# A change to a kernel

A Trainium2 kernel in raw Bass. Each change is traced through the code before it is run; then its result is given, and at the end why.

## The inputs

From the reference program:

~~~python
D_MODEL = 1024
BATCH = 1
SEQ = 256
DEPTH = 2
GRID_W = 64
CTX_LEN = 256
HEAD_DIM = 64
EPS = 1e-6
NEG = -1e30
FOURIER_WIDTH = D_MODEL // 2
FOURIER_GROUPS = 4
FOURIER_GROUP_CH = FOURIER_WIDTH // FOURIER_GROUPS
WIN_Q_HEADS = (D_MODEL // 2) // HEAD_DIM
WIN_KV_HEADS = 2
WIN_RADIUS = 128
WIN_BLOCK = 128
EV_IN_WIDTH = FOURIER_WIDTH + (WIN_Q_HEADS + 2 * WIN_KV_HEADS) * HEAD_DIM
EV_OUT_WIDTH = FOURIER_WIDTH + WIN_Q_HEADS * HEAD_DIM
NA_HEADS = D_MODEL // HEAD_DIM
NA_KH = 8
NA_KW = 16
ROPE_THETA = 10000.0
ROPE_FREQS = HEAD_DIM // 4
D_FF = ((8 * D_MODEL // 3 + 255) // 256) * 256
N_EVEN = (DEPTH + 1) // 2
N_ODD = DEPTH // 2
DEPTH_2 = 1
N_META = 16
D_HY = 512
HY_GROUPS = 8
HY_SHORT = 3
HY_EMB = 33
HY_BANDS = (HY_EMB - 1) // 2
HY_FFN = 64
HY_TARGET = 1e-2
HY_DECAY_HI = 0.3
HY_DECAY_LO = 1.5
D_RG = 1024
RG_HEADS = 8
RG_HEAD_DIM = D_RG // RG_HEADS
RG_CONV = 4
RG_C = 8.0
PEER_HEADS = 8
N_KEYS = 128
N_EXPERTS = N_KEYS * N_KEYS
D_KEY = 256
def setup_inputs(seed=0):
    out = dict(first_inputs(seed))
    for name, value in second_inputs(seed + 1).items():
        if name != "x":
            out[name + "_2"] = value
    return out
def setup_inputs(seed=0):
    import zlib
    import numpy as np
    out = dict(_drawn_inputs(seed))
    spreads = {}
    factors = {'norm1_g': 5.924,
     'norm2_g': 3.662,
     'ev_q_norm': 8.0,
     'ev_k_norm': 8.0,
     'ev_sink': 8.0,
     'od_q_norm': 8.0,
     'od_k_norm': 8.0,
     'od_rel_bias': 8.0,
     'g_final_2': 24.985,
     'b_gate_2': 54.832,
     'hy_freq_2': 37.477,
     'rg_gate_b_2': 200.0,
     'g_ffn_2': 200.0,
     'meta_2': 8.0,
     'g_mix_2': 8.0,
     'hy_conv_b_2': 8.0,
     'hy_w1_2': 2.699,
     'hy_b1_2': 2.699,
     'hy_w2_2': 2.814,
     'hy_b2_2': 3.702,
     'hy_w3_2': 2.704,
     'hy_b3_2': 3.581,
     'rg_conv_b_2': 64.0,
     'rg_gate_w_2': 18.192,
     'rg_lambda_2': 60.672}
    for name, (base, spread) in spreads.items():
        noise = np.random.default_rng([zlib.crc32(name.encode()), seed]).standard_normal(out[name].shape)
        drawn = base * np.exp(spread * noise) if base else spread * noise
        out[name] = __import__('jax').numpy.asarray(drawn.astype(out[name].dtype))
    for name, factor in factors.items():
        out[name] = (out[name] * factor).astype(out[name].dtype)
    return out
~~~

## The kernel

This version passes the check below. Parts that the changes do not touch are left out, as marked.

~~~python
from contextlib import ExitStack
import numpy as np
import concourse.bass as bass
from concourse import mybir
F32 = mybir.dt.float32
F32R = mybir.dt.float32r
U32 = mybir.dt.uint32
ALU = mybir.AluOpType
ACT = mybir.ActivationFunctionType
AX = mybir.AxisListType.X
P = 128
D = 1024
DC = D // P
L = 256
C = 256
T = L + C
# ... lines 17 to 35 left out
RING = 6
PARTS = 3
# ... lines 38 to 43 left out
STREAM = [("ada0a", 16), ("ev_in", 10), ("ada0b", 32), ("ada1a", 16), ("ev_out", 8), ("ffn_gu0", 2 * FC), ("ffn_d0", FC),
          ("od_in", 24), ("ada1b", 32), ("od_out", 8), ("ffn_gu1", 2 * FC), ("ffn_d1", FC),
          ("w_in2a", 16), ("rg_gate0", 2), ("w_in2b", 12), ("w_in2c", 6), ("rg_gate1", 2), ("w_in2d", 10), ("rg_out", 8),
          ("hy_out", 4), ("w_out2", 8), ("wq", 16), ("peer0", AHEAD), ("peer", 2 * KEYS - AHEAD)]
SLOT = {}
_at = 0
for _n, _c in STREAM:
# ... lines 51 to 57 stand in the diff
for _name, _c in STREAM:
    _k = _name in SPLIT
    ORD[_name] = _n[_k]
    for _i in range(_c):
        KIND.append((_k, _n[_k], _name, _i))
        _n[_k] += 1
TILES = [("ev_in", 10), ("ev_out", 8), ("ffn_gu0", 2 * FC), ("ffn_d0", 8), ("od_in", 24), ("od_out", 8),
         ("ffn_gu1", 2 * FC), ("ffn_d1", 8), ("w_in2a", 16), ("rg_gate0", 16), ("w_in2b", 12),
         ("w_in2c", 6), ("rg_gate1", 16), ("w_in2d", 10), ("rg_out", 8), ("hy_out", 8), ("w_out2", 8), ("wq", 16), ("peer0", AHEAD)]
TILE = {}
_at = 0
for _n, _c in TILES:
    TILE[_n] = _at
# ... lines 71 to 74 left out
MIX = [(_n, _j) for _n in ("w_in2a", "w_in2b", "w_in2c", "w_in2d") for _j in range(dict(TILES)[_n])]
# ... lines 76 to 84 left out
P0 = 12288
SQ0 = 20480
R0 = 26624
SQ10, R10 = 24576, 25600
DFTE0 = 29184
# ... lines 90 to 95 stand in the diff
SMALL0 = 42496
PR0 = 0
NP0 = 9792
N0 = 11968
# ... lines 100 to 150 left out
ATT = [dict(pairs=4, qt=4), dict(pairs=8, qt=2)]
UNITS = 32
PAIRS = UNITS // 2
def ada_strip(k, half):
    return (2 * k + k // 4 % 2) % 4 ^ half
def build(nc, t, out):
    with ExitStack() as ctx:
        small_zone = ctx.enter_context(nc.sbuf_tensor("small_zone", [P, NSMALL], F32))
        ring = ctx.enter_context(nc.sbuf_tensor("weight_ring", [P, RING * 1024], F32))
        with nc.sbuf_tensor("main_zone", [P, TAIL0], F32) as main_zone:
            with nc.sbuf_tensor("tail_zone", [P, SMALL0 - TAIL0], F32) as tail_zone:
                pass
        with nc.sbuf_tensor("residual_place", [P, H0], F32):
            with nc.sbuf_tensor("act_parts", [P, 2 * DC * T], F32R) as act_parts:
# ... lines 165 to 170 stand in the diff
                    with nc.sbuf_tensor("mix_w_parts0", [P, 2048], F32R) as mix_w_parts0:
                        with nc.sbuf_tensor("filter_place", [P, PARTB0 - PARTA0 - 2048], F32):
                            with nc.sbuf_tensor("mix_w_parts2", [P, 2048], F32R) as mix_w_parts2:
                                with nc.sbuf_tensor("residual_rows_place", [P, PARTC0 - PARTB0 - 2048], F32):
                                    with nc.sbuf_tensor("merge_rows", [P, DC * L], F32) as merge_rows:
                                        pass
                                    with nc.sbuf_tensor("mix_w_parts1", [P, 2048], F32R) as mix_w_parts1:
                                        pass
        ctx.enter_context(nc.sbuf_tensor("gates_place", [P, TAIL0], F32))
        n2_parts = ctx.enter_context(nc.sbuf_tensor("n2_parts", [P, 2 * DC * L], F32R))
        w_parts = ctx.enter_context(nc.sbuf_tensor("w_parts", [P, PARTS * 2 * 1024], F32R))
        a_parts = ctx.enter_context(nc.sbuf_tensor("a_parts", [P, 3 * 2 * L], F32R))
# ... lines 183 to 189 stand in the diff
        wp = [w_parts[:, r * 2048:(r + 1) * 2048].rearrange("p (h n) -> p h n", h=2) for r in range(PARTS)]
        ap_ = a_parts[:, :].rearrange("p (r h n) -> p r h n", r=3, h=2)
        bank = [ctx.enter_context(nc.psum_tensor(f"bank{i}", [P, 512], F32)) for i in range(8)]
        def sem(name):
            return ctx.enter_context(nc.semaphore(name))
        def view(at, *dims, parts=P):
            n = int(np.prod(dims))
            if at >= SMALL0:
                v = small_zone[0:parts, at - SMALL0:at - SMALL0 + n]
            elif at >= TAIL0:
                assert at + n <= SMALL0
                v = tail_zone[0:parts, at - TAIL0:at - TAIL0 + n]
            else:
                assert at + n <= TAIL0
                v = main_zone[0:parts, at:at + n]
            if len(dims) == 2:
                return v.rearrange("p (a b) -> p a b", a=dims[0])
            if len(dims) == 3:
                return v.rearrange("p (a b c) -> p a b c", a=dims[0], b=dims[1])
            if len(dims) == 4:
                return v.rearrange("p (a b c d) -> p a b c d", a=dims[0], b=dims[1], c=dims[2])
            return v
        def small(name):
            return view(SMALL0 + SM[name], dict(SMALLS)[name])
# ... lines 214 to 216 left out
        landed = [sem(f"weights_landed{r}") for r in range(RING)]
# ... lines 218 to 240 left out
        tile_ready = sem("tile_ready")
# ... lines 242 to 246 left out
        f2_copied = sem("fourier_tokens_copied")
        ada_rows = sem("ada_rows_ready")
# ... lines 249 to 263 left out
        scores_read = sem("scores_read")
        rowmax_ready = sem("rowmax_ready")
        exp_ready = sem("exp_ready")
        rsum_ready = sem("rsum_reciprocal_ready")
        probs_ready = sem("probs_ready")
# ... lines 269 to 274 stand in the diff
        pool_chain = sem("pool_chain")
        hres_ready = sem("second_residual_ready")
        vx_ready = sem("hyena_product_ready")
        ut_ready = sem("hyena_input_transposed")
        ut_copied = sem("hyena_input_copied")
# ... lines 280 to 322 left out
        parts_begun = sem("expert_blocks_begun")
        w_hi = sem("weight_high_parts")
# ... lines 325 to 330 left out
        ev_used = sem("expert_activations_used")
        acc_ready = sem("expert_sum_ready")
        ysq_ready = sem("final_squares_ready")
        yvar_ready = sem("final_var_ready")
# ... lines 335 to 340 stand in the diff
        N2 = view(N20, DC, L)
        raw = view(P0, DC, T)
        gate_act = view(COS0, 2, T)
        TERMS = ((0, 0), (0, 1), (1, 0))
# ... lines 345 to 347 left out
        cond = view(CS_0, DC, CONDW)
        ada_cols = [bank[7][:, 0:32], bank[7][:, 0:96], bank[7][:, 0:64]]
        ada_sums = [view(R0 + 1024, 2, 512), view(R0 + 1024, 2, 512), view(SQ10, 2, 512)]
        ADA_BANKS = [(0, 1), (6, 7), (6, 7)]
# ... lines 352 to 358 stand in the diff
            dict(src=HR[:, :, META:LT], n=L, out=N2, sq=view(SQB0, DC, L), gain="gffn"),
        ]
        BEFORE = {1: "ev_out", 2: "ffn_d0", 3: "od_out", 5: "w_out2"}
        def squared(k, c):
# ... lines 363 to 365 left out
        projections = [view(P0, 10, T), view(P0, 24, T)]
        V = [view(R0, 4, 1, P), view(V10, 4, 8, P)]
        MIXC = [4, 0]
# ... lines 369 to 371 left out
        bias = [[view(BIAS0 + (2 * qt + g) * 8 * L, 8, L) for g in range(2)] for qt in range(QT)]
# ... lines 373 to 375 left out
        CHUNKS = [[(4 + j, T, j // 4, SQ0 + j * T, R0 + j * T) for j in range(5)],
                  [(j, [L, T][j // 8], 2 + j // 8, SQ10 + j % 2 * T, R10 + j % 2 * T) for j in range(16)]]
        def keys_of(l, qt):
            return T if l == 1 or qt < QT else C
        def pairs(l):
            return [(pair, qt) for pair in range(ATT[l]["pairs"]) for qt in range(ATT[l]["qt"])]
        def head(half):
            return slice(64 * half, 64 * half + 64)
        def evacuated(eng, name, count):
            eng.wait_ge(tile_free, TILE[name] + count)
# ... lines 386 to 391 left out
        def _(sp):
            def load(s):
                sp.dma_start(ring[:, (s % RING) * 1024:(s % RING + 1) * 1024], t["stream"][s, :, :]).then_inc(landed[s % RING], 16)
            for s in range(RING):
                load(s)
            def release(s):
# ... lines 398 to 405 stand in the diff
            s = RING
            while s < NSLOTS:
                sem_, v = release(s)
                run = 1
                while s + run < NSLOTS and release(s + run) == (sem_, v + run):
                    run += 1
                if run < 2 * RING:
# ... lines 413 to 415 left out
                    continue
                with sp.Fori(0, run // RING) as i:
                    for j in range(RING):
                        sp.wait_ge(sem_, i * RING + (v + j))
                        src = t["stream"][bass.ds(i * RING + (s + j), 1), :, :].rearrange("a p n -> p (a n)")
                        r = (s + j) % RING
                        sp.dma_start(ring[:, r * 1024:(r + 1) * 1024], src).then_inc(landed[r], 16)
                s += run // RING * RING
# ... lines 424 to 428 left out
        def _(pe):
            def weights(s, i=None):
                v = 16 * (s // RING + 1)
                pe.wait_ge(landed[s % RING], v if i is None else i * 16 + v)
                return ring[:, (s % RING) * 1024:(s % RING + 1) * 1024].rearrange("p (k m) -> p k m", k=8)
            def bank_of(n, i=None):
                if n >= LB:
                    pe.wait_ge(tile_free, n - LB + 1 if i is None else i * RING + (n - LB + 1))
                return bank[n % LB]
            def project(name, count, rhs, w, start=0, until=None, normed_by=None):
                s0, n0 = SLOT[name], TILE[name]
                def tile(j, i=None):
                    wb = weights(s0 + j, i)
                    o = bank_of(n0 + j, i)
                    for k in range(DC):
                        if j == 0 and normed_by is not None:
                            pe.wait_ge(normed, DC * normed_by + k + 1)
                        mm = pe.matmul(o[:, 0:w], wb[:, k, :], rhs[:, k, :], start=(k == 0), stop=(k == DC - 1))
                        if k == 0:
                            mm.then_inc(blocks_used, 1)
                    mm.then_inc(tile_ready, 1)
# ... lines 450 to 463 left out
            def packed(name, tiles, chunks, rhs, w):
                for m in range(tiles):
                    o = bank_of(TILE[name] + m)
                    for k in range(chunks):
                        b = m * chunks + k
                        if b % 8 == 0:
                            wb = weights(SLOT[name] + b // 8)
# ... lines 471 to 473 left out
                    mm.then_inc(tile_ready, 1)
            def ada(phase, name, b, row, first, last):
                wb = weights(SLOT[name] + b).rearrange("p k m -> p (k m)")
# ... lines 477 to 484 left out
                if last and k == DC - 1:
                    mm.then_inc(ada_rows, 1)
            def ada_turn(phase):
                nj = [2, 6, 4][phase]
                pe.wait_ge(ada_rows_copied, 2 * (phase + 1))
                o = ada_cols[phase].rearrange("p (j m s) -> p j m s", m=DC, s=2)
                for m in range(DC):
                    mm = pe.matmul(o[:, :, m, :], ada_sums[phase][:, m // 4, m % 4 * P:(m % 4 + 1) * P],
                                   small("pick")[:, 0:2 * nj], start=True, stop=True)
                mm.then_inc(ada_ready, 1)
# ... lines 495 to 498 left out
            def norm(k):
                d = norms[k]
                w = d["n"] // 4
                for c in range(DC):
                    pe.wait_ge(squares_ready, squared(k, c))
                    for j in range(4):
                        mm = pe.matmul(bank[6][32 * j:32 * j + 32, 0:w], ones[:, 0:32], d["sq"][:, c, j * w:(j + 1) * w],
                                       start=(c == 0), stop=(c == DC - 1))
                mm.then_inc(sumsq_ready, 1)
            def spread_rstd(k):
                w = norms[k]["n"] // 4
                pe.wait_ge(rstd_ready, k + 1)
                for j in range(4):
                    mm = pe.matmul(bank[5][:, j * w:(j + 1) * w], small("strip")[:, j:j + 1].broadcast_to([P, P]),
                                   rstd[:, 0:w], start=True, stop=True)
                mm.then_inc(rstd_spread, 1)
            def project_and_sum(name, rhs, w, k, phase=None):
                for m in range(DC):
                    project(name, DC, rhs, w, m, m + 1)
                    if m == 0 and phase is not None:
                        ada_turn(phase)
                norm(k)
                spread_rstd(k)
            def fourier():
# ... lines 523 to 530 left out
                for u in range(8):
# ... lines 532 to 536 left out
                    def second(u):
                        g, s = u // 2, u % 2
                        pe.wait_ge(f1_copied, u + 1)
                        if u >= 2:
                            pe.wait_ge(f2_copied, u - 1)
# ... lines 542 to 558 left out
                pe.wait_ge(f2_copied, 8)
# ... lines 560 to 581 left out
            def attention(l):
# ... lines 583 to 587 left out
                def scores(i):
                    pair, qt = us[i]
# ... lines 590 to 605 left out
                def values(i):
                    pair, qt = us[i]
                    pe.wait_ge(pt_copied, 2 * (u0 + i) + 2)
                    if i >= 2:
                        pe.wait_ge(o_copied, u0 + i - 1)
# ... lines 611 to 625 left out
                pe.wait_ge(o_copied, u0 + PAIRS)
            def split_block(n, i=None, parts=None):
                pe.wait_ge(w_lo, n + 1 if i is None else i * RING + (n + 1))
                return (fwp if parts is None else parts)[n % PARTS].rearrange("p h (k m) -> p h k m", k=DC)
            def split_tile(name, j, w, k_norm, i=None):
                wb = split_block(ORD[name] + j, i)
                o = bank_of(TILE[name] + j, i)
                for k in range(DC):
                    if j == 0:
                        pe.wait_ge(normed, DC * k_norm + k + 1)
                    for n, (hw, hx) in enumerate(TERMS):
                        mm = pe.matmul(o[:, 0:w], wb[:, hw, k, :], fin[:, hx, k, 0:w],
                                       start=(k == 0 and n == 0), stop=(k == DC - 1 and n == 2))
                        if k == 0 and n == 0:
                            mm.then_inc(parts_begun, 1)
                mm.then_inc(tile_ready, 1)
            def gate_up(l, w):
                name = f"ffn_gu{l}"
                rounds = 2 * FC // RING
                with pe.Fori(0, rounds) as i:
                    for j in range(RING):
                        split_tile(name, j, w, 2 * l + 1, i)
                for j in range(rounds * RING, 2 * FC):
                    split_tile(name, j, w, 2 * l + 1)
            def down(l, w):
                evacuated(pe, f"ffn_gu{l}", 2 * FC)
                name = f"ffn_d{l}"
                for m in range(DC):
                    o = bank_of(TILE[name] + m)
                    for k in range(FC):
                        b = m * FC + k
                        if b % 8 == 0:
                            wb = split_block(ORD[name] + b // 8)
                        for n, (hw, hx) in enumerate(TERMS):
                            mm = pe.matmul(o[:, 0:w], wb[:, hw, b % 8, :], fhid[:, hx, k, 0:w],
                                           start=(k == 0 and n == 0), stop=(k == FC - 1 and n == 2))
                            if b % 8 == 0 and n == 0:
                                mm.then_inc(parts_begun, 1)
                    mm.then_inc(tile_ready, 1)
                if l == 0:
                    norm(2)
                    spread_rstd(2)
            pe.wait_ge(params_in, 32)
            pe.wait_ge(cond_ready, 1)
            for b in range(16):
                ada(0, "ada0a", b, b // DC, b // DC == 0, b // DC == 1)
                if b == 7:
                    norm(0)
            ada_turn(0)
            spread_rstd(0)
            for j in range(10):
                split_tile("ev_in", j, T, 0)
                if j >= 5:
                    qk_sum(0, j - 5)
# ... lines 680 to 686 stand in the diff
                split_tile("od_in", j, L if j < 8 else T, 2)
                if 1 <= j <= 16:
                    qk_sum(1, j - 1)
            for j in range(8):
                v_turn(1, j)
            attention(1)
            project_and_sum("od_out", H[:, :, 0:L], L, 3, 2)
            gate_up(1, L)
            down(1, L)
            norm(4)
            spread_rstd(4)
# ... lines 698 to 704 left out
            def rg_gates(d):
                pe.wait_ge(xc_ready, d + 1)
                name = f"rg_gate{d}"
                for m in range(16):
                    o = bank_of(TILE[name] + m)
                    if m % 8 == 0:
                        wb = weights(SLOT[name] + m // 8)
                    xc = view(XC0, RC, LT)[:, m % 8, :]
                    for h in range(2):
                        a, b = h * LT // 2, (h + 1) * LT // 2
                        mm = pe.matmul(o[:, a:b], wb[:, m % 8, :], xc[:, a:b], start=True, stop=True)
                        if h == 0 and m % 8 == 0:
                            mm.then_inc(blocks_used, 1)
                    mm.then_inc(tile_ready, 1)
            def dft(n):
                kind, f = n // 3, n % 3
                src = [ut, ut, ks[:, 0], ks[:, 1]][kind]
# ... lines 722 to 725 left out
                for tt in range(3):
                    mm = pe.matmul(bank[4 + k % 2][:, :], table[0:TTW[tt], tt, f * P:(f + 1) * P],
                                   src[0:TTW[tt], tt, :], start=(tt == 0), stop=(tt == 2))
                mm.then_inc(dft_ready, 1)
            def mix_first():
                wb = [split_block(ORD["w_in2a"] + j, None, mwp) for j in range(2)]
                o = [bank_of(TILE["w_in2a"] + j) for j in range(2)]
                for k in range(DC):
                    pe.wait_ge(normed, DC * 4 + k + 1)
                    for j in range(2):
                        for n, (hw, hx) in enumerate(TERMS):
                            mm = pe.matmul(o[j][:, 0:LT], wb[j][:, hw, k, :], n0p[:, hx, k, :],
                                           start=(k == 0 and n == 0), stop=(k == DC - 1 and n == 2))
                            if n == 0 and (j, k) in ((0, 0), (1, DC - 1)):
                                mm.then_inc(parts_begun, 1)
                        if k == DC - 1:
                            mm.then_inc(tile_ready, 1)
            def mix(a, b):
                for name, j in MIX[a:b]:
                    wb = split_block(ORD[name] + j, None, mwp)
                    o = bank_of(TILE[name] + j)
                    for k in range(DC):
                        for n, (hw, hx) in enumerate(TERMS):
                            mm = pe.matmul(o[:, 0:LT], wb[:, hw, k, :], n0p[:, hx, k, :],
                                           start=(k == 0 and n == 0), stop=(k == DC - 1 and n == 2))
                            if k == 0 and n == 0:
                                mm.then_inc(parts_begun, 1)
                    mm.then_inc(tile_ready, 1)
# ... lines 754 to 863 left out
            def up(e, b, i=None):
                pe.wait_ge(w_lo, B + b + 1 if i is None else i * RING + (B + b + 1))
                w = wp[(B + b) % PARTS].rearrange("p h (k m) -> p h k m", k=DC)
                for k in range(DC):
                    for n, (hw, hx) in enumerate(TERMS):
                        mm = pe.matmul(bank[e % 3][:, 0:L], w[:, hw, k, :], n2p[:, hx, k, :],
                                       start=(k == 0 and n == 0), stop=(k == DC - 1 and n == 2))
                        if k == 0 and n == 0:
                            mm.then_inc(parts_begun, 1)
                mm.then_inc(eu_ready, 1)
            def spread(e, b, i=None, last=False):
                pe.wait_ge(ea_ready, e + 1 if i is None else i * 3 + (e + 1))
                pe.wait_ge(w_lo, B + b + 1 if i is None else i * RING + (B + b + 1))
                for n in range(4):
                    for m, (ha, hw) in enumerate(TERMS):
# ... lines 879 to 881 left out
                        if n == 0 and m == 0:
                            mm.then_inc(parts_begun, 1)
# ... lines 884 to 899 left out
        def _(act):
# ... lines 901 to 905 left out
            def square(k, c):
                evacuated(act, BEFORE[k], c + 1)
                act.activation(norms[k]["sq"][:, c, :], norms[k]["src"][:, c, :], ACT.Square).then_inc(squares_ready, 1)
            def ada_copy(phase):
                act.wait_ge(ada_rows, phase + 1)
                for half in range(2):
                    act.activation(ada_sums[phase][:, half, :], bank[ADA_BANKS[phase][half]][:, :],
                                   ACT.Copy).then_inc(ada_rows_copied, 1)
            def norm(k):
                d = norms[k]
                if k not in BEFORE:
                    if k == 0:
                        act.wait_ge(x_in, 32)
                    else:
                        high_mix(0)
                        act.wait_ge(x_ready, 1)
                        act.wait_ge(meta_in, 16)
                    act.activation(d["sq"], d["src"], ACT.Square).then_inc(squares_ready, 1)
                    if k == 0:
                        for b in range(PARTS - 1):
                            high("ev_in", b)
                        ada_copy(0)
                    else:
                        high_mix(1)
                act.wait_ge(var_ready, k + 1)
                w = d["n"] // 4
                act.activation(rstd[:, 0:w], rstd[:, 0:w], ACT.Sqrt).then_inc(std_ready, 1)
                if k == 5:
                    return
                for c in range(DC):
                    act.wait_ge(scaled_ready, DC * k + c + 1)
                    if k == 4:
                        act.activation(n0p[:, 0, c, :], d["out"][:, c, :], ACT.Copy).then_inc(fin_hi, 1)
                        continue
                    for a, b, s in halves(d["n"]):
                        shift = MOD[:, d["layer"], 24 * d["which"] + c, s:s + 1]
                        last = act.activation(fin[:, 0, c, a:b], raw[:, c, a:b], ACT.Identity, bias=shift)
                    last.then_inc(fin_hi, 1)
            def tile(name, j):
                act.wait_ge(tile_ready, TILE[name] + j + 1)
                return bank[(TILE[name] + j) % LB]
            def project_in(l, name, j, first):
                if j == 0:
                    high(name, PARTS - 1)
# ... lines 950 to 956 left out
                act.activation(projections[l][:, j, 0:n], b[:, 0:n], ACT.Copy).then_inc(tile_free, 1)
                if j + PARTS < dict(TILES)[name]:
                    high(name, j + PARTS)
# ... lines 960 to 964 left out
            def v_copy(l, j):
# ... lines 966 to 968 left out
                act.wait_ge(vt_ready, done + j + 1)
                act.activation(V[l][:, :, j, :], v_bank(l, j)[:, :].rearrange("p (k n) -> p k n", k=4),
                               ACT.Copy).then_inc(vt_copied, 1)
            def attention(l):
# ... lines 973 to 978 stand in the diff
                            u = 2 * (u0 + i) + half
                            act.wait_ge(rowmax_ready, u + 1)
                            e = att[:, i % 4, half, 0:n + (l == 0)]
                            act.activation(e, e, ACT.Exp, bias=stat[:, 1, u:u + 1], accum_out=stat[:, 2, u:u + 1]).then_inc(exp_ready, 1)
                    j = i - 2
                    if 0 <= j < PAIRS:
                        n = keys_of(l, us[j][1]) // P
                        for half in range(2):
# ... lines 987 to 989 left out
                            act.activation(att_pt[:, j % 2, half, 0:n], bank[2 + half][:, 0:n * P].rearrange("p (k n) -> p k n", k=n),
                                           ACT.Copy).then_inc(pt_copied, 1)
            def high(name, b, i=None, parts=None):
                s, n = SLOT[name] + b, ORD[name] + b
                v = 16 * (s // RING + 1)
                act.wait_ge(landed[s % RING], v if i is None else i * 16 + v)
                if n >= PARTS:
                    act.wait_ge(parts_begun, n - PARTS + 2 if i is None else i * RING + (n - PARTS + 2))
                parts = fwp if parts is None else parts
                act.activation(parts[n % PARTS][:, 0, :], ring[:, (s % RING) * 1024:(s % RING + 1) * 1024],
                               ACT.Copy).then_inc(w_hi, 1)
            def high_mix(b):
                high(*MIX[b], None, mwp)
            def ffn(l, w):
                name = f"ffn_gu{l}"
                high(name, PARTS - 1)
                for m in range(FC):
# ... lines 1007 to 1010 left out
                    for b in (2 * m + 3, 2 * m + 4):
                        if b < 2 * FC:
                            high(name, b)
                done = 0
                for m in range(DC):
                    until = down_blocks(m)
                    for b in range(done, until):
                        high(f"ffn_d{l}", b)
                    done = until
                    if l == 0:
                        if m == DC - 1:
                            for b in range(PARTS - 1):
                                high("od_in", b)
# ... lines 1024 to 1029 stand in the diff
                    square(2 * l + 1, c)
            act.wait_ge(params_in, 32)
            act.wait_ge(cond_cleared, 1)
            act.activation(cond[:, :, 10:12], view(PAR0 + PAR["c"], DC, 2), ACT.Silu).then_inc(cond_ready, 1)
            norm(0)
            for j in range(10):
                project_in(0, "ev_in", j, 4)
# ... lines 1037 to 1039 left out
            for u in range(9):
                if u < 8:
                    act.wait_ge(f1_ready, u + 1)
                    if u >= 2:
                        act.wait_ge(f2_ready, u - 1)
                    act.activation(view(SQ0 + 4096 + 512 * (u % 2), 512), bank[4 + u % 2][:, :], ACT.Copy).then_inc(f1_copied, 1)
# ... lines 1046 to 1052 stand in the diff
            before_ffn(0)
            norm(1)
            ffn(0, T)
            norm(2)
            for j in range(24):
                project_in(1, "od_in", j, 0)
# ... lines 1059 to 1065 left out
            norm(3)
            ffn(1, L)
            norm(4)
# ... lines 1069 to 1071 left out
            def split2(a, b):
                for j in range(a, b):
                    p = tile(*MIX[j])[:, 0:LT]
                    if j < 8:
                        last = act.activation(PR[:, 12 + j, :], p, ACT.Copy)
                    elif j < 16:
                        last = act.activation(PR[:, 12 + j, :], p, ACT.Gelu_apprx_tanh)
                    elif j < 28:
                        last = act.activation(PR[:, j - 16, :], p, ACT.Copy)
# ... lines 1081 to 1084 left out
                    if j + PARTS < len(MIX) and j not in (15, 33, 37):
                        high_mix(j + PARTS)
# ... lines 1087 to 1107 left out
            def dft_copy(n):
# ... lines 1109 to 1111 left out
                act.activation([uf, kf][kind // 2][:, kind % 2, f, :], bank[4 + k % 2][:, :], ACT.Copy).then_inc(dft_copied, 1)
# ... lines 1113 to 1139 left out
            def ut_copy(tt):
                act.wait_ge(ut_ready, tt + 1)
                act.activation(ut[0:TTW[tt], tt, :], bank[6 + tt % 2][0:TTW[tt], :], ACT.Copy).then_inc(ut_copied, 1)
            for m in range(DC):
# ... lines 1144 to 1149 left out
                act.activation(MG[:, m, :], p[:, 0:L], ACT.Copy).then_inc(tile_free, 1)
# ... lines 1151 to 1156 left out
            def key_scores(g):
                for tt in range(QT):
                    n = QT * g + tt
                    act.wait_ge(ks_ready, n + 1)
                    act.activation(s[:, tt, g, :], bank[4 + n % 2][:, :], ACT.Copy).then_inc(ks_copied, 1)
# ... lines 1162 to 1168 left out
            act.activation(n2p[:, 0], N2, ACT.Copy).then_inc(n2_high, 1)
# ... lines 1170 to 1176 left out
            for n, at in enumerate((E1T0, E2T0, GT0)):
                act.wait_ge(picks_t, n + 1)
                act.activation(view(at, L), bank[n][:, 0:L], ACT.Copy).then_inc(picks_copied, 1)
            act.wait_ge(picks_copied, 3)
            for src, at in ((E1T0, NE1T0), (GT0, NGT0)):
                act.activation(view(at, L), view(src, L), ACT.Copy, scale=-1.0).then_inc(negated, 1)
# ... lines 1183 to 1201 left out
            def gates_out(h, i=None):
                for g in (2 * h, 2 * h + 1):
                    act.wait_ge(gate_psum, L // 4 - 3 + g if i is None else i * 4 + (g - 3))
                    o = gates[:, AHEAD:, L - 16 + 4 * g:L - 12 + 4 * g] if i is None else gates[:, AHEAD:, bass.ds(i * 16 + (4 * g - 16), 4)]
                    act.activation(o.rearrange("p e t -> p t e"), bank[g][:, :].rearrange("p (t e) -> p t e", t=4)[:, :, AHEAD:],
                                   ACT.Copy).then_inc(gate_kept, 1)
# ... lines 1208 to 1245 left out
        def _(dve):
# ... lines 1247 to 1257 left out
            def tt_(o, a, b, op):
                return dve.tensor_tensor(o, a, b, op)
# ... lines 1260 to 1269 left out
            def norm(k):
                d = norms[k]
                n = d["n"]
                dve.wait_ge(sumsq_ready, k + 1)
                w = n // 4
                ts(rstd[:, 0:w], bank[6][:, 0:w], 1.0 / D, EPS, ALU.mult, ALU.add).then_inc(var_ready, 1)
                dve.wait_ge(std_ready, k + 1)
                dve.reciprocal(rstd[:, 0:w], rstd[:, 0:w]).then_inc(rstd_ready, 1)
                if k == 4:
                    low_mix(1)
                dve.wait_ge(rstd_spread, k + 1)
                shift = lambda c, s: MOD[:, d["layer"], 24 * d["which"] + c, s:s + 1]
                def low_part(c):
                    dve.wait_ge(fin_hi, DC * k + c + 1)
                    if k == 4:
                        tt_(n0p[:, 1, c, :], d["out"][:, c, :], n0p[:, 0, c, :].bitcast(F32), ALU.subtract).then_inc(normed, 1)
                        return
                    for a, b, s in halves(n):
                        last = stt(fin[:, 1, c, a:b], raw[:, c, a:b], shift(c, s),
                                   fin[:, 0, c, a:b].bitcast(F32), ALU.add, ALU.subtract)
                    last.then_inc(normed, 1)
                for c in range(DC):
                    if k >= 4:
                        stt(d["out"][:, c, :], d["src"][:, c, :], par(d["gain"], c), bank[5][:, 0:n],
                            ALU.mult, ALU.mult).then_inc([scaled_ready, normed][k - 4], 1)
                        if k == 5:
                            continue
                    else:
                        for a, b, s in halves(n):
                            last = stt(raw[:, c, a:b], d["src"][:, c, a:b], GA[:, d["layer"], d["which"], c, s:s + 1],
                                       bank[5][:, a:b], ALU.mult, ALU.mult)
                        last.then_inc(scaled_ready, 1)
                    if c >= 1:
                        low_part(c - 1)
                if k < 5:
                    low_part(DC - 1)
            def tile(name, j):
                dve.wait_ge(tile_ready, TILE[name] + j + 1)
                return bank[(TILE[name] + j) % LB]
            def qk_norm(l):
# ... lines 1310 to 1333 left out
                for j, (c, w, g, sq_at, r_at) in enumerate(CHUNKS[0]):
# ... lines 1335 to 1339 left out
                tt_(projections[0][:, 4:9, :], view(R0, 5, T), view(SQ0, 5, T), ALU.add).then_inc(qk_ready, 1)
            def attention(l):
                u0 = l * PAIRS
                us = pairs(l)
                if l == 1:
                    evacuated(dve, "od_in", 24)
                    dve.wait_ge(w_lo, ORD["od_in"] + 24)
                for i in range(PAIRS + 3):
                    if i < PAIRS:
                        pair, qt = us[i]
                        n = keys_of(l, qt)
                        if i >= 4:
                            dve.wait_ge(pt_ready, 2 * (u0 + i - 4) + 2)
                        for half in range(2):
# ... lines 1354 to 1357 left out
                            if l == 0:
                                dve.tensor_copy(s[:, n:n + 1], par("sink", pair + 4 * half))
                                if n == T:
                                    last = tt_(s[:, 0:T], b[:, 0:T], mask_e[:, qt, :], ALU.add)
                                else:
                                    last = dve.tensor_copy(s[:, 0:n], b[:, 0:n])
                            else:
# ... lines 1365 to 1367 left out
                                last = tt_(s[:, 0:L], b[:, 0:L], bias[qt][pair // 4][:, 2 * (pair % 4) + half, :], ALU.add)
# ... lines 1369 to 1372 left out
                    if 0 <= j < PAIRS:
                        for half in range(2):
                            u = 2 * (u0 + j) + half
                            dve.wait_ge(exp_ready, u + 1)
                            dve.reciprocal(stat[:, 3, u:u + 1], stat[:, 2, u:u + 1]).then_inc(rsum_ready, 1)
                    j = i - 3
# ... lines 1379 to 1387 stand in the diff
                    b = tile(name, m)
                    for a, e, s in halves(w):
                        last = stt(X[:, m, a:e], b[:, a:e], MOD[:, l, chunk + m, s:s + 1], X[:, m, a:e], ALU.mult, ALU.add)
                    last.then_inc(tile_free, 1)
            def low(name, b, i=None, parts=None):
                s, n = SLOT[name] + b, ORD[name] + b
                dve.wait_ge(w_hi, n + 1 if i is None else i * RING + (n + 1))
                parts = fwp if parts is None else parts
                tt_(parts[n % PARTS][:, 1, :], ring[:, (s % RING) * 1024:(s % RING + 1) * 1024],
                    parts[n % PARTS][:, 0, :].bitcast(F32), ALU.subtract).then_inc(w_lo, 1)
            def low_mix(b):
                low(*MIX[b], None, mwp)
            def ffn(l, w):
                name = f"ffn_gu{l}"
                low(name, PARTS - 1)
                for m in range(FC):
                    if 2 * m + 3 < 2 * FC:
                        low(name, 2 * m + 3)
# ... lines 1406 to 1409 left out
                    tt_(fhid[:, 1, m, 0:w], p, fhid[:, 0, m, 0:w].bitcast(F32), ALU.subtract).then_inc(tile_free, 2)
                    if 2 * m + 4 < 2 * FC:
                        low(name, 2 * m + 4)
                name, done = f"ffn_d{l}", 0
                for m in range(DC):
                    until = down_blocks(m)
                    for b in range(done, until):
                        low(name, b)
                    done = until
                    if l == 0 and m == DC - 1:
                        for n in range(PARTS - 1):
                            low("od_in", n)
                    b = tile(name, m)
                    for a, e, s in halves(w):
                        last = stt(X[:, m, a:e], b[:, a:e], MOD[:, l, 40 + m, s:s + 1], X[:, m, a:e], ALU.mult, ALU.add)
# ... lines 1425 to 1429 left out
            for b in range(PARTS - 1):
                low("ev_in", b)
# ... lines 1432 to 1448 left out
            dve.tensor_copy(HR[:, :, META:LT], X[:, :, 0:L]).then_inc(x_ready, 1)
# ... lines 1450 to 1632 left out
            for m in range(DC):
                b = tile("hy_out", m)
                tt_(MT[:, m % 2, :], b[:, 0:L], PR[:, 28 + m, META:LT], ALU.mult).then_inc(tile_free, 1)
                dve.wait_ge(tile_free, TILE["hy_out"] + m + 1)
# ... lines 1637 to 1745 left out
            def gated(e):
# ... lines 1747 to 1750 left out
                tt_(ap_[:, e % 3, 1, :], gates[:, e, :], ap_[:, e % 3, 0, :].bitcast(F32), ALU.subtract).then_inc(ea_ready, 1)
            def activate(e, i=None):
# ... lines 1753 to 1764 left out
                tt_(ap_[:, e % 3, 1, :], p, ap_[:, e % 3, 0, :].bitcast(F32), ALU.subtract).then_inc(ea_ready, 1)
            for e in range(AHEAD):
                low("peer", e, None, wp)
                gated(e)
            low("peer", AHEAD, None, wp)
            for e in range(AHEAD, AHEAD + 3):
                low("peer", 2 * e + 1 - AHEAD, None, wp)
                activate(e)
                low("peer", 2 * e + 2 - AHEAD, None, wp)
            with dve.Fori(1, (KEYS - AHEAD) // 3) as i:
                for e in range(AHEAD, AHEAD + 3):
                    low("peer", 2 * e + 1 - AHEAD, i, wp)
                    activate(e, i)
                    low("peer", 2 * e + 2 - AHEAD, i, wp)
            for e in range(AHEAD + (KEYS - AHEAD) // 3 * 3, KEYS):
                if e + 1 < KEYS:
                    low("peer", 2 * e + 1 - AHEAD, None, wp)
                activate(e)
                low("peer", min(2 * e + 2, 2 * KEYS - 1) - AHEAD, None, wp)
# ... lines 1784 to 1795 left out
        def _(pool):
            pool.dma_start(view(SMALL0, NSM), t["smalls"][:, :]).then_inc(params_in, 16)
            pool.dma_start(view(PAR0, NPAR), t["params"][:, :]).then_inc(params_in, 16)
            pool.dma_start(X[:, :, 0:L], t["xT"].rearrange("(c p) n -> p c n", p=P)).then_inc(x_in, 16)
            pool.dma_start(X[:, :, L:T], t["ctxT"].rearrange("(c p) n -> p c n", p=P)).then_inc(x_in, 16)
            pool.wait_ge(ada_rows, 1)
# ... lines 1802 to 1804 left out
            pool.dma_start(view(SIN0, T), t["rope_sin"][:, :]).then_inc(even_in, 16)
            evacuated(pool, "ev_in", 10)
            pool.wait_ge(even_in, 16 * 4)
            pool.wait_ge(qk_normed, QKN[0])
            pool.tensor_tensor(view(R0, 5, T), projections[0][:, 4:9, :],
# ... lines 1810 to 1815 stand in the diff
                        e = att[:, i % 4, half, 0:keys_of(l, qt)]
                        pool.tensor_scalar(e, e, stat[:, 3, u:u + 1], 1.0, ALU.mult, ALU.mult).then_inc(probs_ready, 1)
            attention(0)
            evacuated(pool, "ffn_d0", DC)
            pool.wait_ge(normed, DC * 3)
            pool.dma_start(view(MASKO0, QT * L), t["mask_odd"][:, :]).then_inc(bias_in, 16)
            for qt in range(QT):
                for qr in range(2):
                    r0 = 3 - (2 * qt + qr)
                    for g in range(2):
                        src = t["rel_bias"][8 * g:8 * g + 8, :, r0 * 64:(r0 + 4) * 64].rearrange("h q k -> q h k")
                        pool.dma_start(bias[qt][g][64 * qr:64 * qr + 64], src).then_inc(bias_in, 16)
            pool.wait_ge(bias_in, 16 * 9)
            for qt in range(QT):
                for g in range(2):
                    last = pool.tensor_tensor(bias[qt][g], bias[qt][g],
                                              mask_o[:, qt, :].unsqueeze(1).broadcast_to([P, 8, L]), ALU.add)
            last.then_inc(bias_masked, 1)
            attention(1)
            evacuated(pool, "ffn_d1", DC)
# ... lines 1836 to 1844 left out
            pool.wait_ge(tile_ready, TILE["w_in2d"] + 10)
# ... lines 1846 to 1850 left out
            pool.tensor_tensor(n2p[:, 1], N2, n2p[:, 0].bitcast(F32), ALU.subtract).then_inc(n2_split, 1)
# ... lines 1852 to 1855 left out
            def stage(slot, j, i=None):
                for n, at in enumerate((E1T0, GT0)):
# ... lines 1858 to 1937 left out
    return dict(smalls=smalls, rope_cos=cos, rope_sin=sin, dft_even=dft_even, mask_even=mask_even,
                mask_odd=np.ascontiguousarray(mask_odd), dft_cos=rows(np.cos(a), FQ), dft_sin=rows(np.sin(a), FQ),
                idft_cos=rows(((np.cos(a) * wf) / N).T, LT), idft_sin=rows(((np.sin(a) * wf) / N).T, LT),
                decay=np.concatenate([rows(dec, HY), rows(decb, HY)], 1), hyena_z=z.T.astype(f))
# ... lines 1942 to 1948 left out
def layout(x):
    pair = np.concatenate([np.arange(64) + 64 * h for j in range(4) for h in (j, j + 4)])
    ev_in, ev_out = x["ev_w_in"][0], x["ev_w_out"][0]
    ev_in = np.concatenate([ev_in[:, :512], ev_in[:, 512 + pair], ev_in[:, 1024:]], 1)
    ev_out = np.concatenate([ev_out[:512], ev_out[512 + pair]], 0)
# ... lines 1954 to 1956 left out
        "ev_in": tiled(ev_in), "ev_out": tiled(ev_out),
        "od_in": tiled(x["od_w_in"][0]), "od_out": tiled(x["od_w_out"][0]),
# ... lines 1959 to 2022 left out
~~~

## The check

Each version is built for the chip and then run in the instruction-level simulator with its race detector on. The run must end, and the outputs must be finite and agree with the reference within bounds. A version can fail by a data race, a semaphore race, a deadlock, NaN or inf, wrong values, a read of memory that it has not written, or a refusal by the build. The simulator fills memory that was never written with NaN and refuses most reads of bytes that still belong to an earlier tile.

## Change 1, to the kernel above

~~~diff
--- before.py
+++ after.py
@@ -51,7 +51,7 @@
     SLOT[_n] = _at
     _at += _c
 NSLOTS = _at
-SPLIT = ("ev_in", "ffn_gu0", "ffn_d0", "od_in", "ffn_gu1", "ffn_d1", "w_in2a", "w_in2b", "w_in2c", "w_in2d", "peer")
+SPLIT = ("ev_in", "ev_out", "ffn_gu0", "ffn_d0", "od_in", "ffn_gu1", "ffn_d1", "w_in2a", "w_in2b", "w_in2c", "w_in2d", "peer")
 ORD = {}
 KIND = []
 _n = [0, 0]
@@ -90,6 +90,8 @@
 MASKE0 = 30720
 BIAS0 = 26624
 ATT0 = 34816
+FOUR0 = 17408
+OUTP0 = 19456
 COS0 = 40960
 SIN0 = 41472
 MASKO0 = 41984
@@ -165,6 +167,9 @@
                 with nc.sbuf_tensor("ffn_hidden_parts", [P, 2 * FC * T], F32R) as ffn_hidden_parts:
                     with nc.sbuf_tensor("first_w_parts", [P, PARTS * 2 * 1024], F32R) as first_w_parts:
                         pass
+                with nc.sbuf_tensor("even_rows_place", [P, OUTP0 - P0], F32):
+                    with nc.sbuf_tensor("out_w_parts", [P, PARTS * 2 * 1024], F32R) as out_w_parts:
+                        pass
         with nc.sbuf_tensor("mixer_rows_place", [P, NP0], F32):
             with nc.sbuf_tensor("n0_parts", [P, 2 * DC * LT], F32R) as n0_parts:
                 with nc.sbuf_tensor("mixer_gates_place", [P, PARTA0 - NP0 - 2 * DC * LT], F32):
@@ -183,7 +188,8 @@
         fin = act_parts[:, :].rearrange("p (h c n) -> p h c n", h=2, c=DC)
         fhid = ffn_hidden_parts[:, :].rearrange("p (h c n) -> p h c n", h=2, c=FC)
         fwp = [first_w_parts[:, r * 2048:(r + 1) * 2048].rearrange("p (h n) -> p h n", h=2) for r in range(PARTS)]
-        mwp = [w[:, :].rearrange("p (h n) -> p h n", h=2) for w in (mix_w_parts0, mix_w_parts1, mix_w_parts2)]
+        owp = [out_w_parts[:, r * 2048:(r + 1) * 2048].rearrange("p (h n) -> p h n", h=2) for r in range(PARTS)]
+        mwp = [w[:, :].rearrange("p (h n) -> p h n", h=2) for w in (mix_w_parts1, mix_w_parts2, mix_w_parts0)]
         n0p = n0_parts[:, :].rearrange("p (h c n) -> p h c n", h=2, c=DC)
         MG = merge_rows[:, :].rearrange("p (c n) -> p c n", c=DC)
         n2p = n2_parts[:, :].rearrange("p (h c n) -> p h c n", h=2, c=DC)
@@ -269,6 +275,9 @@
         pt_ready = sem("probs_transposed")
         pt_copied = sem("probs_transposed_copied")
         o_ready = sem("attention_out_ready")
+        o_hi = sem("attention_out_high_parts")
+        four_hi = sem("fourier_high_parts")
+        four_split = sem("fourier_low_parts")
         o_copied = sem("attention_out_copied")
         act_chain = sem("act_chain")
         dve_chain = sem("dve_chain")
@@ -335,6 +344,7 @@
         ystd_ready = sem("final_std_ready")
         out_ready = sem("out_ready")
         out_done = sem("out_done")
+        FOUR = view(FOUR0, 4, T)
         X = view(X0, DC, T)
         H = view(H0, DC, T)
         HR = view(HR0, DC, LT)
@@ -352,7 +362,7 @@
         PR = view(PR0, 44, LT)
         norms = [
             dict(src=X, n=T, out=H, sq=view(SQ0, DC, T), layer=0, which=0),
-            dict(src=X, n=T, out=H, sq=view(SQ0, DC, T), layer=0, which=1),
+            dict(src=X, n=T, out=H, sq=view(P0, DC, T), layer=0, which=1),
             dict(src=X, n=T, out=H, sq=view(H0, DC, T), layer=1, which=0),
             dict(src=X[:, :, 0:L], n=L, out=H[:, :, 0:L], sq=view(SQ0, DC, L), layer=1, which=1),
             dict(src=HR, n=LT, out=view(RAW0, DC, LT), sq=view(SQB0, DC, LT), gain="gmix"),
@@ -398,8 +408,8 @@
                 split, n, name, i = KIND[s - RING]
                 if split:
                     return w_lo, n + 1
-                if name == "ada0a" and KIND[s - RING + 1][0]:
-                    return ada_rows, 1
+                if name in ("ada0a", "ada1a") and KIND[s - RING + 1][0]:
+                    return ada_rows, 1 + (name == "ada1a")
                 if KIND[s - RING + 1][0]:
                     return tile_free, TILE[name] + dict(TILES)[name]
                 return blocks_used, n + 2
@@ -680,7 +690,21 @@
             fourier()
             v_turn(0, 0)
             attention(0)
-            project_and_sum("ev_out", H, T, 1, 1)
+            pe.wait_ge(four_split, 4)
+            for m in range(DC):
+                wb = split_block(ORD["ev_out"] + m, None, owp)
+                o = bank_of(TILE["ev_out"] + m)
+                for c in range(DC):
+                    for n, (hw, hx) in enumerate(TERMS):
+                        mm = pe.matmul(o[:, 0:T], wb[:, hw, c, :], fin[:, hx, c, :],
+                                       start=(c == 0 and n == 0), stop=(c == DC - 1 and n == 2))
+                        if c == 0 and n == 0:
+                            mm.then_inc(parts_begun, 1)
+                mm.then_inc(tile_ready, 1)
+                if m == 0:
+                    ada_turn(1)
+            norm(1)
+            spread_rstd(1)
             gate_up(0, T)
             down(0, T)
             for j in range(24):
@@ -973,6 +997,9 @@
                 u0 = l * PAIRS
                 us = pairs(l)
                 for i in range(PAIRS + 2):
+                    if l == 0 and i == PAIRS:
+                        for b in range(PARTS - 1):
+                            high("ev_out", b, None, owp)
                     if i < PAIRS:
                         n = keys_of(l, us[i][1])
                         for half in range(2):
@@ -1024,6 +1051,8 @@
                         square(2, m)
             def before_ffn(l):
                 for c in range(DC):
+                    if l == 0 and c + PARTS - 1 < DC:
+                        high("ev_out", c + PARTS - 1, None, owp)
                     if c == DC - 1:
                         for b in range(PARTS - 1):
                             high(f"ffn_gu{l}", b)
@@ -1046,7 +1075,7 @@
                 if u >= 1:
                     v = u - 1
                     act.wait_ge(f2_ready, v + 1)
-                    act.activation(H[:, v // 2, (v % 2) * L:(v % 2 + 1) * L], bank[2 + v % 2][:, 0:L], ACT.Copy).then_inc(f2_copied, 1)
+                    act.activation(FOUR[:, v // 2, (v % 2) * L:(v % 2 + 1) * L], bank[2 + v % 2][:, 0:L], ACT.Copy).then_inc(f2_copied, 1)
             v_copy(0, 0)
             attention(0)
             ada_copy(1)
@@ -1379,9 +1408,20 @@
                     if 0 <= j < PAIRS:
                         pair, qt = us[j]
                         dve.wait_ge(o_ready, u0 + j + 1)
+                        if l == 0:
+                            o = bank[4 + j % 2][:, 0:P]
+                            hi, lo = (fin[:, h, MIXC[0] + pair, qt * P:(qt + 1) * P] for h in range(2))
+                            dve.tensor_copy(hi, o).then_inc(o_hi, 1)
+                            dve.wait_ge(o_hi, j + 1)
+                            tt_(lo, o, hi.bitcast(F32), ALU.subtract).then_inc(o_copied, 1)
+                            if j >= PAIRS - PARTS + 1:
+                                low("ev_out", j - (PAIRS - PARTS + 1), None, owp)
+                            continue
                         dve.tensor_copy(H[:, MIXC[l] + pair, qt * P:(qt + 1) * P], bank[4 + j % 2][:, 0:P]).then_inc(o_copied, 1)
             def residual(name, l, chunk, w):
                 for m in range(DC):
+                    if l == 0 and m + PARTS - 1 < DC:
+                        low("ev_out", m + PARTS - 1, None, owp)
                     if m == DC - 1:
                         for n in range(PARTS - 1):
                             low(f"ffn_gu{l}", n)
@@ -1810,6 +1850,13 @@
                                view(COS0, T).unsqueeze(1).broadcast_to([P, 5, T]), ALU.mult).then_inc(cos_ready, 1)
             def attention(l):
                 for i, (pair, qt) in enumerate(pairs(l)):
+                    if l == 0 and 4 <= i < 8:
+                        c = i - 4
+                        pool.wait_ge(f2_copied, 8)
+                        pool.tensor_copy(fin[:, 0, c, :], FOUR[:, c, :]).then_inc(four_hi, 1)
+                        pool.wait_ge(four_hi, c + 1)
+                        pool.tensor_tensor(fin[:, 1, c, :], FOUR[:, c, :], fin[:, 0, c, :].bitcast(F32),
+                                           ALU.subtract).then_inc(four_split, 1)
                     for half in range(2):
                         u = 2 * (l * PAIRS + i) + half
                         pool.wait_ge(rsum_ready, u + 1)
~~~

### Trace

1. The diff in order.
 - `SPLIT` gains `ev_out`, so `ORD` and `KIND` renumber.
 - `FOUR0`, `OUTP0`, `out_w_parts` and `owp` are added, and `mwp` is permuted.
 - Semaphores `o_hi`, `four_hi`, `four_split` are added.
 - `FOUR` is a view; norm 1's `sq` moves from SQ0 to P0.
 - SP `release` treats `ada1a` like `ada0a`.
 - PE replaces `project_and_sum("ev_out")` by a three-term loop.
 - ACT gains `high("ev_out", ...)` in attention and in `before_ffn`; the f2 copy goes to `FOUR`.
 - DVE splits the attention output and gains `low("ev_out", ...)`.
 - Pool splits `FOUR` into `fin`.

2. Addresses, in floats per partition. X takes 4096 and `act_parts` takes 2·8·512 = 8192, which ends at P0 = 12288. So `fin[:,0]` lies on H (4096..8192) and `fin[:,1]` on 8192..12288. `projections[0]` is 12288..17408, and `FOUR` is 17408..19456. `out_w_parts` starts at 12288 + 7168 = 19456 and ends at 25600. It covers SQ0 and the fourier scratch (24576..25600), but not R0 = 26624, where `V[0]` and the ada sums of phases 0 and 1 live. `ffn_hidden_parts` (2·22·512 = 22528) reaches 34816 and is larger than the new branch, so the allocation does not grow.

3. Renumbering. ev_in is n = 0..9, ev_out 10..17, ffn_gu0 starts at 18 (was 10). Does any physical place move? A shift of 8 turns slot r into (r+2)%3. For `mwp`, old slot 0 (`mix_w_parts0`) must now be slot 2, old 1 slot 0, old 2 slot 1. The new list (1, 2, 0) gives exactly that, so mixer blocks keep their places. `fwp` slots rotate inside one region. Fori loops advance by RING = 6, a multiple of 3, so slots stay fixed across trips.

4. The peer parts. `wp` is not permuted. Old counts before peer are 10+44+22+24+44+22+44 = 210, slot 0; new 218, slot 2. If B is `ORD["peer"]`, peer block 0 moves from the first third of `w_parts` to the last. PE uses `(B + b) % PARTS` and ACT and DVE use `n % PARTS`, so they agree. Whether something else still lives in that third when the first peer parts are written stands in left-out lines; no printed line shows a conflict.

5. Ring release. Is an ev_out slot overwritten early? It is now split, so it is released at `w_lo` n+1, after `low` read the ring; `low` itself waited on `w_hi`. The last ada1a block previously counted on the next block incrementing `blocks_used`, which ev_out no longer does. The new branch returns `ada_rows, 2`, reached when phase 1 (ada0b and ada1a) finishes on PE. Earlier ada1a blocks have a nonsplit successor and keep n+2. The reduced `blocks_used` total matches `KIND`, since both omit ev_out.

6. Part-slot reuse. `high` for n = 12 waits for `parts_begun` 11, the first matmul of block 10 (ev_out 0), so block 9 is finished. For n = 13 it waits for 12: block 11 begun, block 10, the previous owner of `owp` slot 1, finished. The Trainium skill's TensorE page states that matmuls complete in program order. At n = 18 it waits for 17, at 19 for 18, which is ev_out's m = 7 begun. The sequence has no gap, since PE increments once per ev_out block.

7. Could this deadlock? ACT at i = 16 performs high 0 and 1, needing `parts_begun` 9 and 10 from ev_in, and the ring. Their landing needs ada1a releases; PE's placement of these ada blocks is left out. DVE at j = 14 and 15 performs low 0 and 1, so PE has `w_lo` 11 and 12. PE m = 0 runs, then `ada_turn(1)` waits for `ada_rows_copied` 4, which ACT gives before `before_ffn`. ACT c = 0 does high 2 (needs m = 0 begun), DVE m = 0 does low 2, and PE m = 2 follows. At c = m = 5 block 7 is split. At c = 7 ACT wants `parts_begun` 18; PE m = 7 has `w_lo` 18 from DVE m = 5 and banks freed through m = 6. DVE at m = 7 then finds `w_hi` 19 and 20. The chain advances.

8. When are the `owp` bytes free? First writes are n = 10 in slot 1 (21504..23552) and n = 11 in slot 2 (23552..25600). The fourier scratch was read by PE before `f2_ready` 8, which ACT waited for. SQ0's rope products feed `qk_ready`, before scores and softmax, and ACT has waited for `rowmax_ready` through the last unit. Later `fhid` writes on 19456..25600 follow `tile_ready` of gate_up, after every ev_out matmul.

9. The `fin` writers. DVE copies the bank to hi, raises `o_hi` and waits j+1 before the subtraction, so the same-engine read-after-write warned of on the VectorE page is guarded. The subtraction has one PSUM and one SBUF input, within the PSUM page's limit. `o_copied` comes after both bank reads. Pairs 0..3 by qt 0..3 fill all of chunks 4..7, both halves. PE ends attention on `o_copied` u0+16, so it sees them.

10. Pool fills chunks 0..3 at i = 4..7. `f2_copied` 8 covers 4 chunks by 2 halves of 256, which is all 512 columns of `FOUR`. Each subtraction waits for `four_hi` c+1, and PE waits for `four_split` 4. Both operands are SBUF, legal for GpSimd. Is PE still reading the old `fin`? f2 follows ev_in in PE order, so no. ACT's fourier copies precede its attention, so Pool's wait cannot close a cycle.

11. Norm 1's squares now land on 12288..16384, which is also `raw`. ACT writes square c after ev_out tile c is evacuated, when scores no longer read the projections. DVE writes `raw` only after `rstd_spread`, behind PE's reads of all squares. `fin` is rewritten for the FFN after `scaled_ready`, also behind ev_out's matmuls. `fwp` writes for ffn_gu0 touch ATT0 = 34816, after attention's last PE read, as step 6's wait for 18 ensures.

12. Python details hold: the tuple unpack yields two views, and `continue` skips only the old H copy for l = 0. H chunks 0..3 have no other printed reader before norm 1. Three more semaphores fit unless the left-out list is nearly full.

13. Forecast: the riskiest new access is the `owp` write over SQ0 and the fourier scratch, closed by `f2_ready` and `rowmax_ready`; slot reuse is closed by `parts_begun`. The remaining doubt is the rotated peer slot. A pass is expected.

Verdict before the run: it passes the check (chance of passing: 77 in 100).

### Result

The version passed the check. It also gave the right result on a Trainium2 chip.

## Why change 1 passed

A near version failed with a data race:

~~~text
RaceCondition: Single-core race (core 0)
READ(ffn_hidden_parts) without proper synchronization with prior op WRITE(mix_w_parts0) which is Activation instruction #540, but this READ is only synchronized with Activation instructions through #539.
Prior Instruction I-9023 : ACT Activation wait:S[expert_blocks_begun]>=173 out=[dt.float32r@mix_w_parts0_set:[[2048, 128], [1, 1024]]] in=[dt.float32@weight_ring_set+2048:[[6144, 128], [1, 1024]], 0, 1, 0] func=ActivationFunctionType.Copy  update:S[weight_high_parts]++1
[cut]
~~~

From that version to this one:

~~~diff
--- before.py
+++ after.py
@@ -190,5 +190,5 @@
         fwp = [first_w_parts[:, r * 2048:(r + 1) * 2048].rearrange("p (h n) -> p h n", h=2) for r in range(PARTS)]
         owp = [out_w_parts[:, r * 2048:(r + 1) * 2048].rearrange("p (h n) -> p h n", h=2) for r in range(PARTS)]
-        mwp = [w[:, :].rearrange("p (h n) -> p h n", h=2) for w in (mix_w_parts0, mix_w_parts1, mix_w_parts2)]
+        mwp = [w[:, :].rearrange("p (h n) -> p h n", h=2) for w in (mix_w_parts1, mix_w_parts2, mix_w_parts0)]
         n0p = n0_parts[:, :].rearrange("p (h c n) -> p h c n", h=2, c=DC)
         MG = merge_rows[:, :].rearrange("p (c n) -> p c n", c=DC)
~~~

The change was most exposed at the rotation of the weight-part slots. `SPLIT` now counts 8 `ev_out` blocks, so `ORD["w_in2a"]` moves from 166 to 174 and block 0 moves from slot 1 to slot 0. The line that keeps it right is `(mix_w_parts1, mix_w_parts2, mix_w_parts0)`: slot 0 now names the buffer that slot 1 named before.

The place matters because `high_mix(0)` runs before `act.wait_ge(x_ready, 1)`. Its only guard against the matmuls of `down(1, L)` is the wait on `parts_begun` for `n - PARTS + 2`, which is 173 for n = 174, exactly the message's wait. The 173rd increment is the start of block 172, the 21st of the 22 in `ffn_d1` (152 to 173), so `down` may still be reading `fhid`.

In the near version slot 0 was `mix_w_parts0`. The message shows that write, taken from ring offset 2048 (slot 278 % 6 = 2), racing with a READ of `ffn_hidden_parts`. The reader is likely a matmul in `down(1, L)`; the message does not name it. The later `high_mix(1)` stands behind `x_ready`.

The rule comes from code and message: the block written early needs a buffer clear of `fhid`. The exact addresses of `PARTA0`, `PARTB0` and `PARTC0` are not printed.

The trace in hindsight. The forecast was right. Step 3 decided it: it recounted the shift and showed that `mwp` keeps every mixer block in its old place, though it did not say why block 0 may not move onto `fhid`.

Step 11 is false in one number: "step 6's wait for 18 ensures". The write at 34816 is n = 18, slot 0, and it waits for 17; that still suffices, since ev_out's matmuls follow attention on PE.

Step 2's start of H, step 4's rotated peer slot, step 7's placement of the ada blocks and step 12's semaphore total rested on left-out lines. The pass settles the peer-slot doubt for the simulator, and the correct chip result agrees.

To carry over. When a change adds blocks to a shared modulo-slot sequence, recompute the slot of every later user. Where the slots are separate buffers, check that the block written earliest still lands in memory that no running matmul reads.
